# A change to a kernel

A Trainium2 kernel in raw Bass. Each change is traced through the code before it is run; then its result is given, and at the end why.

## The inputs

From the reference program:

~~~python
D_MODEL = 2048
BATCH = 1
SEQ = 256
DEPTH = 1
MEM_LEN = 256
XA_HEADS = 4
XA_HEAD_DIM = D_MODEL // XA_HEADS
MIX_WIDTH = D_MODEL
POOL_WIDTH = MIX_WIDTH // 2
POOL_WINDOWS = (2, 4, 8, 16)
POOL_GROUP = POOL_WIDTH // len(POOL_WINDOWS)
DN_HEAD_DIM = 128
DN_WIDTH = MIX_WIDTH - POOL_WIDTH
DN_HEADS = DN_WIDTH // DN_HEAD_DIM
DN_CONV = 4
DN_CHUNK = 64
IN_WIDTH = POOL_WIDTH + 4 * DN_WIDTH + 2 * DN_HEADS
D_FF = 256 * ((8 * D_MODEL // 3 + 255) // 256)
FFN_CONV = 3
EPS = 1e-6
HEAD_DIM = 128
MIX_WIDTH_2 = D_MODEL
NSA_HEADS = MIX_WIDTH_2 // 2 // HEAD_DIM
NSA_KV_GROUPS = 2
NSA_HPG = NSA_HEADS // NSA_KV_GROUPS
MOBA_HEADS = MIX_WIDTH_2 // 2 // HEAD_DIM
CMP_LEN = 32
CMP_STRIDE = 16
CMP_HIDDEN = HEAD_DIM
SEL_LEN = 64
SEL_TOPK = 16
WINDOW = 512
MOBA_BLOCK = 256
MOBA_TOPK = 3
D_FF_2 = 4 * D_MODEL
ROPE_THETA = 10000.0
NSA_Q_CHUNK = 64
MOBA_Q_CHUNK = 16
NSA_Q_W = NSA_HEADS * HEAD_DIM
NSA_KV_W = NSA_KV_GROUPS * HEAD_DIM
NSA_GATE_W = 3 * NSA_HEADS
def setup_inputs(seed=0):
    out = dict(first_inputs(seed))
    for name, value in second_inputs(seed + 1).items():
        if name != "x":
            out[name + "_2"] = value
    return out
def setup_inputs(seed=0):
    import zlib
    import numpy as np
    out = dict(_drawn_inputs(seed))
    spreads = {}
    factors = {'mix_norm_g': 3.356,
     'pool_scale': 4.976,
     'dn_norm_g': 6.804,
     'xa_norm_g': 8.0,
     'mem_norm_g': 8.0,
     'ffn_norm_g': 4.615,
     'ffn_conv_b': 8.0,
     'final_norm_g': 2.804,
     'b_ada_2': 3.421,
     'pre_norm_mix_2': 3.849,
     'post_norm_mix_2': 11.135,
     'cmp_k_pos_2': 8.0,
     'cmp_v_pos_2': 19.36,
     'pre_norm_ffn_2': 3.583,
     'post_norm_ffn_2': 12.682}
    for name, (base, spread) in spreads.items():
        noise = np.random.default_rng([zlib.crc32(name.encode()), seed]).standard_normal(out[name].shape)
        drawn = base * np.exp(spread * noise) if base else spread * noise
        out[name] = __import__('jax').numpy.asarray(drawn.astype(out[name].dtype))
    for name, factor in factors.items():
        out[name] = (out[name] * factor).astype(out[name].dtype)
    return out
~~~

## The kernel

This version passes the check below. Parts that the changes do not touch are left out, as marked.

~~~python
import numpy as np
from contextlib import ExitStack, contextmanager
import concourse.bass as bass
from concourse import mybir
F32 = mybir.dt.float32
F32R = mybir.dt.float32r
ALU = mybir.AluOpType
ACT = mybir.ActivationFunctionType
AX = mybir.AxisListType
P = 128
T = 256
NH = T // P
D = 2048
KT = D // P
# ... lines 15 to 22 left out
XA_D = 512
# ... lines 24 to 28 left out
UK = 4
# ... lines 30 to 36 left out
TAB_W = sum(w for _, w in TAB.values())
# ... lines 38 to 40 left out
    parts, at, n = [], {}, 0
# ... lines 42 to 44 left out
        at[name] = (n, a.shape[1])
# ... lines 46 to 82 left out
CONST, CAT = constant_table()
# ... lines 84 to 92 left out
        self.rank = {x[1:]: i for i, x in enumerate(g)}
# ... lines 94 to 123 left out
def program(nc, A, out):
    PH = plan()
    order = list(PH.values())
    with ExitStack() as ctx:
        sems = {}
        def S(name):
            if name not in sems:
                sems[name] = ctx.enter_context(nc.semaphore(name))
            return sems[name]
        def fixed(name, shape, dt=F32):
            return ctx.enter_context(nc.sbuf_tensor(name, shape, dt))
# ... lines 135 to 142 left out
        hhi = fixed("hhi", [P, KT, T], F32R)
        hlo = fixed("hlo", [P, KT, T], F32R)
        cst = fixed("cst", [P, CONST.shape[1]])
        tab = fixed("tab", [P, TAB_W])
# ... lines 147 to 150 left out
        gains = table("gains", KT)
# ... lines 152 to 182 left out
        TA = ctx.enter_context(nc.psum_tensor("TA", [P, 1024], F32))
        TB = ctx.enter_context(nc.psum_tensor("TB", [P, 1024], F32))
        def C(name, lo=0, n=None):
# ... lines 186 to 212 left out
        ar = Arena()
        p1 = ar("p1", [P, NH, IN_W])
        norm_at = ar.at
# ... lines 216 to 220 left out
        keys = ("KB", "KBT", "KT", "QT", "DT", "LT", "YY", "TT", "MT", "AA", "SQ")
        late = [ar(f"t{i}", [P, 8, P])[:, :, :] for i in range(8)]
        DN = [dict(zip(keys, rings + [flat8, rings[2], hd(0, 0)])),
              dict(zip(keys, late[0:7] + [hd(1, 0), late[7], late[2], late[2]]))]
        TG = [DN[0]["MT"], DN[1]["KBT"]]
        ar = Arena(); ar.at = norm_at
# ... lines 227 to 234 stand in the diff
        xq = kv[:, :, 0:D]
        xpr = [kv[:, 0, 1024 * i:1024 * i + 1024].rearrange("p (a b) -> p a b", b=T) for i in range(2)]
        xpT = [kv[:, 1, 1024 * i:1024 * i + 1024].rearrange("p (a b c) -> p a b c", b=4, c=P) for i in range(2)]
        ar = Arena(); ar.at = level(arena0 + 4 * NH * 2 * D)
        mhi = ar("mhi", [P, KT, T], F32R); mlo = ar("mlo", [P, KT, T], F32R)
        square = ar("square", [P, D])
# ... lines 241 to 243 left out
        ar = Arena(); ar.at = level(arena0)
        bhi = ar("bhi", [P, KT, T], F32R); blo = ar("blo", [P, KT, T], F32R)
        fhi = nc.alloc_sbuf_tensor_at("fhi", [P, 24, T], F32R, offset=hh0); flo = ar("flo", [P, 24, T], F32R)
        tok = [ar(f"tok{i}", [P, NH, 512]) for i in range(2)]
        ft = ar("ft", [P, 4, T]); fsg = ar("fsg", [P, 4, T])
        ar = Arena()
        xg = ar("xg", [P, NH, D]); fgb = ar("fgb", [P, D]); xn_f = ar("xn_f", [P, NH, D])
        fsums, fsum, fmean, froot, frs = beta, *(s16[0][:, 4 * i:4 * i + 4] for i in range(4))
        ar = Arena()
# ... lines 253 to 255 left out
        qTm = nc.alloc_sbuf_tensor_at("qTm", [P, 8, T], F32, offset=ring0 + 4096 * 2)
        kTm = nc.alloc_sbuf_tensor_at("kTm", [P, 8, T], F32, offset=ring0 + 4096 * (NRING + 2))
# ... lines 258 to 261 left out
        ar.at = cmp_at
        posT = ar("posT", [P, 2, 32]); w2c = ar("w2c", [P, 2, P]); hid = ar("hid", [P, 62])
        ar = Arena(); ar.at = scr2
# ... lines 265 to 267 left out
        ar = Arena(); ar.at = scr2 - 16384
        w1c = ar("w1c", [P, 32, P])
        ar = Arena()
# ... lines 271 to 273 left out
        ar = Arena()
        o3 = ar("o3", [P, NH, D]); osq = [o2, o3]
        ar.at = level(ar.at)
# ... lines 277 to 319 left out
        def cross_pe(pe, turn, last_queries):
# ... lines 321 to 342 left out
            def values(i):
                pT, h0 = cross_tiles(i)[1], CROSS[i][1]
                pe.wait_ge(*N("xatt", "c", i + 1))
                for j in range(2):
                    n = 2 * i + j
                    if n >= 2:
                        pe.wait_ge(*N("xatt", "lo", n - 1))
# ... lines 350 to 368 left out
        def cross_act(act, last_queries):
            def exps(i):
# ... lines 371 to 373 left out
                for j in range(2):
                    m = nc.scalar.activation(pr[:, j, :], GP[:, i, j * T:j * T + T], ACT.Exp, bias=nm[i % 2][:, j:j + 1],
                                             scale=XA_D ** -0.5, accum_out=sme[i % 2][:, j:j + 1])
# ... lines 377 to 381 left out
            def upper(n):
# ... lines 383 to 385 left out
                nc.scalar.copy(hhi[:, k:k + 4, hf * P:hf * P + P], v(TB, P)[:, 4 * (n % 2):4 * (n % 2) + 4, :]).then_inc(N("xatt", "hi")[0], 1)
# ... lines 387 to 401 left out
        def cross_dve(dve, link):
# ... lines 403 to 413 left out
            def lower(n):
                hf, h0 = CROSS[n // 2]
                k = 4 * (h0 + n % 2)
                dve.wait_ge(*N("xatt", "hi", n + 1))
                nc.vector.tensor_tensor(hlo[:, k:k + 4, hf * P:hf * P + P], v(TB, P)[:, 4 * (n % 2):4 * (n % 2) + 4, :],
                                        hhi[:, k:k + 4, hf * P:hf * P + P].bitcast(F32), ALU.subtract).then_inc(N("xatt", "lo")[0], 1)
# ... lines 420 to 481 left out
        def attention_pe(pe, turn, nm_, us, behind={}, ahead={}):
# ... lines 483 to 497 left out
            def values(i):
                nonlocal ngroup
                for gr in us[i]["groups"]:
                    pe.wait_ge(*N(nm_, "c", i + 1))
                    if ngroup >= 2:
                        pe.wait_ge(*N(nm_, "lo", ngroup - 1))
# ... lines 504 to 539 left out
        def attention_act(act, nm_, us, behind={}):
# ... lines 541 to 549 left out
            def upper(i):
                nonlocal ng
                for gr in us[i]["groups"]:
                    act.wait_ge(*N(nm_, "o", ng + 1))
                    t = slice(gr["hf"] * P, gr["hf"] * P + P)
                    nc.scalar.copy(hhi[:, gr["kt0"]:gr["kt0"] + 4, t], v(TB, P)[:, 4 * (ng % 2):4 * (ng % 2) + 4, :])\
                        .then_inc(N(nm_, "hi")[0], 1)
# ... lines 557 to 573 left out
        def attention_dve(dve, link, nm_, us):
            ng = 0
            def mask_max(i):
# ... lines 577 to 592 left out
                nc.vector.tensor_scalar(nm[i % 2], mx[i % 2], -u["scale"], None, ALU.mult).then_inc(N(nm_, "m")[0], 1)
# ... lines 594 to 607 left out
            def lower(i):
                nonlocal ng
                for gr in us[i]["groups"]:
                    dve.wait_ge(*N(nm_, "hi", ng + 1))
                    t = slice(gr["hf"] * P, gr["hf"] * P + P)
                    a = slice(gr["kt0"], gr["kt0"] + 4)
                    nc.vector.tensor_tensor(hlo[:, a, t], v(TB, P)[:, 4 * (ng % 2):4 * (ng % 2) + 4, :],
                                            hhi[:, a, t].bitcast(F32), ALU.subtract).then_inc(N(nm_, "lo")[0], 1)
# ... lines 616 to 630 left out
        later = [(qT2, 0, [0, 128, 256, 384], TA), (qT2, 4, [512, 640, 768, 896], TB),
                 (kT2, 0, [KV0 + 512, KV0 + 640, KV0 + 1024, KV0 + 1152], TA)]
        blocks = [(qTm, 0, [QM0 + P * i for i in range(4)], TA), (qTm, 4, [QM0 + P * i for i in range(4, 8)], TB),
                  (kTm, 0, [QM0 + 1024 + P * i for i in range(4)], TB), (kTm, 4, [QM0 + 1024 + P * i for i in range(4, 8)], TB)]
        def turn_in2(turn, nm_, part):
            _, _, cs, tp = part
            for f, c in enumerate(cs):
                for h in range(NH):
                    m = turn(tp[:, f * T + h * P:f * T + h * P + P], p2[:, h, c:c + P])
            m.then_inc(N(nm_, "t")[0], 1)
        def turn_in2_act(act, nm_, part, n):
            dst, a, _, tp = part
            act.wait_ge(*N(nm_, "t", n))
            nc.scalar.copy(dst[:, a:a + 4, :], v(tp, T)).then_inc(N(nm_, "c")[0], 1)
# ... lines 645 to 653 stand in the diff
            out = {at: list(fs) for at, fs in more.items()}
            for v_, f in table.items():
                t_, at = spot(v_)
# ... lines 657 to 660 left out
        def unit_source(q, it, b, u):
            n = q.name
            if n.startswith("wi"):
                return wsrc(A["w_in"], (2 * it + b) * 428 + wi_block(q) * 428, 428, 0, u)
            if n == "w_in2a":
                return wsrc(A["w_in_2"], (2 * it + b) * W2A, W2A, 0, u)
            if n in ("w_in2b", "w_in2c"):
                return wsrc(A["w_in_2"], NSA_W + (2 * it + b) * 512 + (2048 if n == "w_in2c" else 0), 512, 0, u)
            if n in ("w_oa", "w_ob"):
                return wsrc(A["w_o_2"], b * 512 + (1024 if n == "w_ob" else 0), 512, 0, u)
            if n in ("mix_out", "xkva", "xkvb", "xq", "xo"):
                w = A[{"mix_out": "w_mix_out", "xkva": "w_xkv", "xkvb": "w_xkv", "xq": "w_xq", "xo": "w_xo"}[n]]
                return wsrc(w, (2 * it + b) * 512 + (2048 if n == "xkvb" else 0), 512, 0, u)
            if n in ("ffn1a", "ffn1b"):
                return wsrc(A["w_gate" if b == 0 else "w_up"], (it + (6 if n == "ffn1b" else 0)) * 512, 512, 0, u)
            if n in ("down1a", "down1b"):
                return wsrc(A["w_down"], (q.nb * it + b) * 512, 512, 6 if n == "down1b" else 0, u)
            if n.startswith("up2"):
                return wsrc(A["w_up_2"], (2 * it + b) * 512 + 2048 * int(n[3:]), 512, 0, u)
            return wsrc(A["w_down_2"], (2 * it + b) * 512, 512, 4 * int(n[5:]), u)
        @block.sync
        def _(sp):
            def iteration(q, it, last_cols=False, slots=None):
                for j, (kind, b, u) in enumerate(q.seq):
                    if slots is not None and j not in slots:
                        continue
                    sp.wait_ge(S("unit_used"), (it * len(q.seq) + (q.unit0 + j - NSLOT + 1)) * 2 + CREDIT)
                    if kind == "a":
                        src = wsrc(A["w_ada_2"], (it + q.ada0) * 512, 512, 0, u)
                        dst = raw[j % NSLOT][:, :, :]
                    elif last_cols and b == 1:
                        src = wsrc(A["w_in_2"], NSA_W - W2A, W2A, 0, u)
                        dst = raw[j % NSLOT][:, :, 0:W2A]
                    else:
                        src = unit_source(q, it, b, u)
# ... lines 696 to 706 stand in the diff
            columns(2)
            iteration(order[0], 0, slots=[2])
            columns(3)
            iteration(order[0], 0, slots=range(3, len(order[0].seq)))
            with loop(sp, order[0].n - 1) as i:
                iteration(order[0], i + 1)
            for q in order[1:]:
                n = q.n - 1 if q.name == "w_in2a" else q.n
                with loop(sp, n) as it:
# ... lines 716 to 718 left out
            for b in range(4):
                sp.wait_ge(S("y_done"), b + 1)
                sp.dma_start(out[0, 0:P, 512 * b:512 * b + 512], x[:, 0, 512 * b:512 * b + 512]).then_inc(S("out_done"), 16)
        @block.gpsimd
        def _(g):
            link = Chain(g, S("pool_step"))
            def rope(c0, n, h):
# ... lines 726 to 730 left out
                g.tensor_tensor(rp[2][:, 0:n, :], x1, sn, ALU.mult)
                link(g.tensor_tensor(rp[3][:, 0:n, :], x2, cs, ALU.mult))
                g.tensor_tensor(x1, rp[0][:, 0:n, :], rp[1][:, 0:n, :], ALU.subtract)
# ... lines 734 to 740 stand in the diff
            g.dma_start(wpool[:, :, :, :], A["w_pool"]).then_inc(S("pool_in"), 16)
            for n in range(6):
                g.wait_ge(S("cv_s"), n + 1)
                cb = cbuf[n % 3][:, :, :]
                g.tensor_tensor(cb, cb, csg[:, :, :], ALU.mult).then_inc(S("cv_m"), 1)
            def joined(hf, e, level):
                a = slice(4 * e, 4 * e + 4)
# ... lines 748 to 766 left out
            def decayed(n):
                old, new = SW[(n + 1) % 2], SW[n % 2]
                hf, c = divmod(n, 2)
                for e in range(2):
                    a = slice(4 * e, 4 * e + 4)
# ... lines 772 to 788 left out
            gated(0)
            decayed(2)
            gated(1)
# ... lines 792 to 797 stand in the diff
            g.dma_start(fgb[:, :], A["final_norm_g"].partition_broadcast(P)).then_inc(S("fgb_in"), 16)
            g.wait_ge(S("norm_lo"), 40)
            for dst, name in ((posT[:, 0, :], "cmp_k_pos_2"), (posT[:, 1, :], "cmp_v_pos_2"),
                              (w2c[:, 0, :], "cmp_k_w2_2"), (w2c[:, 1, :], "cmp_v_w2_2")):
                g.dma_start(dst, A[name]).then_inc(S("cmp_in"), 16)
            g.dma_start(w1c[:, :, :], A["cmp_k_w1_2"]).then_inc(S("w1_in0"), 16)
# ... lines 804 to 814 left out
        def _(pe):
            def turn(dst, src, n=P):
                return pe.transpose(dst, src, ident[0:n, 0:n] if n != P else ident)
            def product(q, ahi, alo, ready, mid=None, end=None, first=None, points={}, halves=None):
                def last_units(it, b):
                    for h in range(NH):
                        t = slice(h * P, h * P + P)
                        o = GP[:, 2 * b + h, 0:q.width]
                        for u in (q.units - 2, q.units - 1):
                            for s in range(2):
                                pe.wait_ge(S("unit_used"), it * (2 * len(q.seq)) + 2 * (q.unit0 + q.seq.index(("g", b, u))) + s + 1 + CREDIT)
                                r = (q.rank[b, u] * 2 + s) % NRING
# ... lines 827 to 835 left out
                def iteration(it, late):
                    for b, u in q.rank:
# ... lines 838 to 845 left out
                        for s in range(2):
                            if b == 0 and halves:
                                pe.wait_ge(*halves(u, s))
# ... lines 849 to 851 left out
                            for k in range(2):
                                kt = u * UK + 2 * s + k
                                first, last = kt == 0, kt == q.units * UK - 1
                                for h in range(NH):
                                    t = slice(h * P, h * P + P)
                                    o = GP[:, 2 * (b % 2) + h, 0:q.width]
                                    pe.matmul(o, ahi[:, kt, t], whi[r][:, k, 0:q.width], start=first, stop=False)
# ... lines 859 to 865 left out
                        if (b, u) in points:
                            points[b, u]()
                        if isinstance(it, int) and (it, b, u) in points:
                            points[it, b, u]()
                    if q.ada:
# ... lines 871 to 874 left out
                        for j in range(4):
                            m = turn(TB[:, 512 + j * P:512 + (j + 1) * P], ada_acc[:, j * P:(j + 1) * P])
                        m.then_inc(S("ada_sum"), 1)
                if end or first:
                    iteration(0, first)
                    if q.n > 1:
                        with loop(pe, q.n - 1) as i:
                            iteration(i + 1, (lambda: end(i)) if end else None)
                    return (lambda: end(q.n - 1)) if end else None
# ... lines 884 to 914 stand in the diff
                    pe.wait_ge(S("evac1"), 2)
                    pe.wait_ge(S("pool_in"), 32)
                else:
                    pe.wait_ge(S("pool_mix"), i)
                for f in range(2):
                    for h in range(NH):
                        c = i * 256 + f * P
                        to = slice(P, T) if h else slice(0, P + 16)
                        m = pe.matmul(v(TB, T)[:, f, to], p1[:, h, c:c + P], pmat[:, i, h, to],
                                      start=(h == 0), stop=(h == 1), skip_group_check=True)
                m.then_inc(S("pool_m"), 1)
            def pool_out(i):
# ... lines 927 to 929 left out
                for f in range(2):
                    for k in range(2):
                        m = pe.matmul(TB[:, 512 + f * T:512 + (f + 1) * T], wpool[:, i, k, f * P:(f + 1) * P], mixT[:, k, :],
                                      start=(k == 0), stop=(k == 1), skip_group_check=True)
                m.then_inc(S("pool_y"), 1)
            def conv_turn(g):
# ... lines 936 to 940 left out
                for f in range(4):
                    for h in range(NH):
                        c = QKV + 512 * g + P * f
                        m = turn(v(TA, T)[:, f, h * P:h * P + P], p1[:, h, c:c + P])
                m.then_inc(S("cv_t"), 1)
            def conv_back(g):
# ... lines 947 to 951 left out
                back = TB if g < 5 else TA
                if g == 5:
                    pe.wait_ge(S("cv_c"), 6)
                for h in range(NH):
                    for f in range(4):
                        m = turn(back[:, h * 512 + f * P:h * 512 + f * P + P], cbuf[g % 3][:, f, h * P:h * P + P])
                m.then_inc(S("cv_b"), 1)
            todo = {0: [lambda: pool_mean(0)], 1: [lambda: conv_turn(0)], 2: [lambda: (pool_out(0), pool_mean(1))],
                    4: [lambda: (pool_out(1), pool_mean(2))], 5: [lambda: conv_turn(1)], 6: [lambda: (pool_out(2), pool_mean(3))],
# ... lines 961 to 968 stand in the diff
            def halves(hf):
                if hf:
                    return [GP[:, 2 * i:2 * i + 2, :].rearrange("p a (h b) -> p (a h) b", b=P) for i in range(2)]
                return v(TA, P), v(TB, P)
            AB = [halves(hf) for hf in range(NH)]
            pe.wait_ge(S("gp_g"), 1)
            pe.wait_ge(S("cst_in"), 16)
# ... lines 976 to 1073 left out
            for n in range(4):
# ... lines 1075 to 1077 left out
                both, other, r2 = AB[hf][c], AB[hf][1 - c], slice(64 - 64 * c, 128 - 64 * c)
# ... lines 1079 to 1100 left out
            def dn_turn():
                for hf in range(NH):
                    pe.wait_ge(S("dn_y"), hf + 1)
                    if hf:
                        pe.wait_ge(S("dn_oc"), 2)
                    for h in range(8):
                        m = turn(AB[0][hf][:, h, :], DN[hf]["MT"][:, h, :])
                    m.then_inc(S("dn_yt"), 1)
# ... lines 1109 to 1116 stand in the diff
            def key_turn(k):
                for g in (2 * k, 2 * k + 1):
                    if g >= 2:
                        pe.wait_ge(S("kx_c"), g - 1)
                    for j in range(2):
                        for h in range(NH):
                            m = turn(raw_bank(g)[:, j * T + h * P:j * T + h * P + P], kv[:, h, (2 * g + j) * P:(2 * g + j + 1) * P])
                    m.then_inc(S("kx_t"), 1)
            def query_turn(g):
# ... lines 1126 to 1132 left out
                for f in range(4):
                    for h in range(NH):
                        c = (4 * g + f) * P
                        m = turn((TB if g == 3 else TA)[:, f * T + h * P:f * T + h * P + P], kv[:, h, c:c + P])
                m.then_inc(N("qx", "t")[0], 1)
            product(PH["xq"], hhi, hlo, lambda u: (S("norm_lo"), 16 + 2 * u + 2),
                    first=lambda: pe.wait_ge(S("norm_lo"), 24), points={unit_of(k): lambda k=k: key_turn(k) for k in range(4)} |
                    {unit_of(v_): lambda g=g: query_turn(g) for g, v_ in enumerate((6, 10, 14))})
            cross_pe(pe, turn, lambda: query_turn(3))
            product(PH["xo"], hhi, hlo, lambda u: N("xatt", "lo", (3, 4, 7, 8)[u]), first=lambda: None,
                    points={unit_of(v_): lambda k=k: raw_turn(3, k) for k, v_ in enumerate((6, 7, 10, 11, 14, 15))})
# ... lines 1144 to 1166 left out
            rest = product(PH["ffn1a"], bhi, blo, lambda u: (S("norm_lo"), 24 + 2 * u + 2), ffn1_mid(ba), ffn1_end(ba),
                           points={(0, 0, 1): lambda: (raw_turn(3, 6), raw_turn(3, 7))})
# ... lines 1169 to 1171 left out
            def second_turn(i, g):
# ... lines 1173 to 1177 left out
                if g >= 6:
                    pe.wait_ge(S("norm_lo"), 32 + 8 * i + g - 5)
# ... lines 1180 to 1182 left out
                m.then_inc(S("norm_t"), 1)
            for g in range(6):
                second_turn(0, g)
            product(PH["w_in2a"], hhi, hlo, None, first=lambda: None, halves=lambda u, s: (S("norm_lo"), 32 + 2 * u + s + 1),
                    points={(0, 0, 0): lambda: (second_turn(0, 6), second_turn(0, 7))})
# ... lines 1188 to 1217 left out
            product(PH["w_in2b"], hhi, hlo, lambda u: (S("norm_lo"), 40), first=lambda: None,
                    points={(0, 0, 3): lambda: cmp_turn(0), (1, 0, 2): lambda: (cmp_second(0), cmp_turn(1))}
# ... lines 1220 to 1237 left out
            product(PH["w_in2c"], hhi, hlo, lambda u: (S("norm_lo"), 40),
                    points={(0, 0): lambda: cmp_first(1, 3), (0, 2): lambda: (cmp_second(1), later_turn(0)), (1, 0): lambda: later_turn(1), (1, 2): lambda: later_turn(2)})
# ... lines 1240 to 1251 left out
            product(PH["w_oa"], hhi, hlo, lambda u: N("natt", "lo", 8),
                    points={divmod(i + 1, 4): lambda i=i: gate_row(0, i) for i in range(4)})
# ... lines 1254 to 1269 left out
            for s in range(4):
                rest = product(PH[f"up2{s}"], hhi, hlo, lambda u: (S("norm_lo"), 48), up2_turn(s, 0), up2_turn(s, 1),
                               halves=None if s else (lambda u, s: (S("norm_lo"), 40 + 2 * u + s + 1)),
                               points={} if s else {(0, 0, 0): lambda: (second_turn(1, 6), second_turn(1, 7))})
                product(PH[f"down2{s}"], f2hi, f2lo, lambda u: (S("f2_lo"), 4 * s + u + 3), first=rest,
                        points={(0, *divmod(i + 1, 4)): lambda i=i: gate_row(1, i) for i in range(4)} if s == 2 else {})
        @block.scalar
        def _(act):
# ... lines 1278 to 1303 left out
            def phase(q, hooks, peel=False, last={}, ahead=True, head={}, lead=LEAD):
# ... lines 1305 to 1313 left out
                elif m:
                    with loop(act, m) as it:
                        body(q, it, (q, it + 1), hooks, lead)
                if not same:
                    both = {at: hooks.get(at, []) + last.get(at, []) for at in hooks.keys() | last.keys()}
# ... lines 1319 to 1326 stand in the diff
                    for e in range(2):
                        act.wait_ge(S(f"evac{e}"), 1 + PH[("mix_out", "xo")[s - 2]].ev1)
                for h in hs:
                    if 2 * s + h:
                        act.wait_ge(S("norm_ss"), 2 * s + h)
                    nc.scalar.activation(square[:, :], raws[s][0][:, h, :], ACT.Square, accum_out=(ss2 if s else ssm[0])[:, h:h + 1]).then_inc(S("norm_ss"), 1)
            def raw_root(s):
                act.wait_ge(S("norm_ms"), s + 1)
# ... lines 1335 to 1344 stand in the diff
                    def f(it):
                        e = b % 2
                        act.wait_ge(S("mm_done"), block_end(q, it, b) + NRING)
# ... lines 1348 to 1350 left out
                        if scale is not None:
                            act.wait_ge(S("raw_rs"), scale + 1)
                            for h in range(NH):
                                m = nc.scalar.activation(dst[:, h, bass.ds(col, q.width)], GP[:, 2 * e + h, 0:q.width], ACT.Copy,
                                                         scale=scale_of[scale][:, h:h + 1])
# ... lines 1356 to 1360 left out
            act.wait_ge(S("tab_in"), 16)
# ... lines 1362 to 1371 left out
            def gate_exps():
                act.wait_ge(S("gp_ax"), 1)
                nc.scalar.activation(zc, zb, ACT.Exp, scale=-1.0)
                nc.scalar.activation(ea, ea, ACT.Exp).then_inc(S("gp_e"), 1)
            def pool_mean(i):
# ... lines 1377 to 1379 left out
                nc.scalar.copy(mixT[:, :, :], v(TB, T)[:, 0:2, :]).then_inc(S("pool_mix"), 1)
# ... lines 1381 to 1397 left out
            def conv_store(g):
                act.wait_ge(S("cv_b"), g + 1)
                c = QKV + 512 * g
                nc.scalar.copy(p1[:, :, c:c + 512], v(TB if g < 5 else TA, 512)).then_inc(S("cv_e"), 1)
# ... lines 1402 to 1434 left out
            for step in ((0,), (1,), (2,), (3,)):
                for hf in range(NH):
                    for j in step:
# ... lines 1438 to 1443 left out
                        else:
                            nc.scalar.copy(DN[hf][("KT", "KBT", "QT")[j]], AB[hf][j % 2]).then_inc(S("dn_tc"), 1)
# ... lines 1446 to 1476 left out
            def out_upper(hf):
                act.wait_ge(S("dn_yt"), hf + 1)
                nc.scalar.copy(hhi[:, 8:16, hf * P:hf * P + P], AB[0][hf]).then_inc(S("dn_hi"), 1)
# ... lines 1480 to 1495 left out
            def key_copy(k):
                for g in (2 * k, 2 * k + 1):
                    act.wait_ge(S("kx_t"), g + 1)
                    nc.scalar.copy(kTx[:, 2 * g:2 * g + 2, :], raw_bank(g).rearrange("p (a b) -> p a b", b=T)).then_inc(S("kx_c"), 1)
            def query_copy(g):
                act.wait_ge(*N("qx", "t", g + 1))
                nc.scalar.copy(qTx[:, 4 * g:4 * g + 4, :], v(TB if g == 3 else TA, T)).then_inc(N("qx", "c")[0], 1)
# ... lines 1503 to 1506 left out
            def ffn1(q, fb0):
# ... lines 1508 to 1515 left out
                def gate(it):
                    act.wait_ge(S("f1_tg"), it + fb0 + 1)
                    act.wait_ge(S("f1_lo"), it + fb0 + 1)
                    for f in range(4):
                        c = 16 * (it + fb0) + 4 * f
                        m = nc.scalar.activation(ft[:, f, :], v(TA, T)[:, f, :], ACT.Identity,
                                                 scale=ffn_w[:, bass.ds(c + 2, 1)], bias=ffn_w[:, bass.ds(c + 3, 1)])
# ... lines 1523 to 1556 left out
            def second_scaled(i, k):
                X, xn, r = seconds[i][0:3]
# ... lines 1559 to 1561 left out
            def second_upper(i, g):
                act.wait_ge(S("norm_f"), 8 * i + g + 1)
                nc.scalar.copy(hhi[:, 2 * g:2 * g + 2, :], fbx[g % 2].rearrange("p (a b) -> p a b", b=T)).then_inc(S("norm_hi"), 1)
# ... lines 1565 to 1581 left out
            def cmp_copy(j):
# ... lines 1583 to 1585 left out
                nc.scalar.copy(kTc, v(TA, T)[:, 0:2, :]).then_inc(S("cmp_kt"), 1)
# ... lines 1587 to 1589 left out
            def cmp_out(j):
                act.wait_ge(S("cmp_o"), j + 1)
                if j == 0:
                    nc.scalar.copy(kcT, TB[:, 0:30].rearrange("p (a b) -> p a b", b=15)).then_inc(S("cmp_oc"), 1)
                else:
                    nc.scalar.copy(vc, TB[0:CMP_N, 0:256].rearrange("p (a b) -> p a b", b=P)).then_inc(S("cmp_oc"), 1)
            def at(n, f):
                return lambda it: f() if it == n else None
            def cmp_weights():
                act.wait_ge(S("cmp_hid"), 1)
                act.dma_start(w1c[:, :, :], A["cmp_v_w1_2"]).then_inc(S("w1_in1"), 16)
# ... lines 1601 to 1616 left out
            def gate_copy(n, i):
                act.wait_ge(S("gate_mm"), 4 * n + i + 1)
                nc.scalar.copy(gpb[n][:, 512 * i:512 * i + 512], TA[:, 512 * (i % 2):512 * (i % 2) + 512]).then_inc(S("gpb"), 1)
# ... lines 1620 to 1659 left out
            def up2(q, s):
# ... lines 1661 to 1665 left out
                def square(e):
                    def f(it):
                        act.wait_ge(S(f"f2_t{e}"), it + 2 * s + 1)
                        act.wait_ge(S("f2_lo"), 2 * it + 4 * s + e + 1)
                        nc.scalar.activation(fq2[e][:, :, :], v((TA, TB)[e], T), ACT.Square).then_inc(S(f"f2_q{e}"), 1)
# ... lines 1671 to 1691 left out
        def _(dve):
# ... lines 1693 to 1719 left out
            def body(q, it, nxt, hooks, lead=LEAD):
# ... lines 1721 to 1730 left out
                def ada_out():
                    dve.wait_ge(S("ada_sum"), it + q.ada0 + 2)
                    nc.vector.tensor_reduce(mod[:, bass.ds(4 * (it + q.ada0), 4)], v(TB, P)[:, 4:8, :], AX.X, ALU.add).then_inc(S("ada_read"), 1)
# ... lines 1734 to 1742 left out
            def phase(q, hooks, peel=False, links=0, last={}, ahead=True, head={}, lead=LEAD):
# ... lines 1744 to 1754 left out
                elif m:
# ... lines 1756 to 1761 left out
            def raw_mean(s):
                dve.wait_ge(S("norm_ss"), 2 * s + 2)
                nc.vector.tensor_scalar(ms2 if s else ssm[1], ss2 if s else ssm[0], 1.0 / D, EPS, ALU.mult, ALU.add).then_inc(S("norm_ms"), 1)
            def raw_scale(s):
                dve.wait_ge(S("norm_rt"), s + 1)
                nc.vector.reciprocal(scale_of[s], rt2 if s else ssm[2]).then_inc(S("raw_rs"), 1)
            def raw_lower(s, k):
                n = 8 * s + k
# ... lines 1770 to 1776 stand in the diff
                return {v_: (lambda k=k: raw_lower(s, k)) for k, v_ in enumerate(spots)}
            def add_to_x(q):
                def hook(b):
# ... lines 1780 to 1785 left out
                return {q.rank[b, q.units - 1] + 1 + LEAD: [hook(b)] for b in range(q.nb)}
# ... lines 1787 to 1789 left out
            dve.wait_ge(S("tab_in"), 16)
# ... lines 1791 to 1849 left out
            dve.wait_ge(S("cst_in"), 16)
# ... lines 1851 to 1890 left out
            def level(lv, which):
                for hf in range(NH):
                    X = DN[hf][which]
                    for e in range(2):
                        a = slice(4 * e, 4 * e + 4)
                        dve.wait_ge(S("lv_z"), lv * 4 + (2 * hf + e + 5))
                        TTo(X[:, a, :], X[:, a, :], AB[hf][0][:, a, :], ALU.subtract).then_inc(S("lv_u"), 1)
# ... lines 1898 to 1949 left out
            def out_lower():
                for hf in range(NH):
                    t = slice(hf * P, hf * P + P)
                    dve.wait_ge(S("dn_hi"), hf + 1)
                    TTo(hlo[:, 8:16, t], AB[0][hf], hhi[:, 8:16, t].bitcast(F32), ALU.subtract).then_inc(S("dn_lo"), 1)
# ... lines 1955 to 1962 left out
            def ffn1(q, fb0):
# ... lines 1964 to 1975 left out
                def up(it):
                    dve.wait_ge(S("f1_tu"), it + fb0 + 1)
                    TTo(ft[:, :, :], v(TB, T), ft[:, :, :], ALU.mult).then_inc(S("f1_f"), 1)
# ... lines 1979 to 1992 left out
            def final_gain(b):
# ... lines 1994 to 1996 left out
                c = slice(512 * b, 512 * b + 512)
# ... lines 1998 to 2000 left out
            def last_block(it):
                dve.wait_ge(S("mm_done"), block_end(PH["down1b"], it, 3) + NRING)
                c = slice(1536, 2048)
# ... lines 2004 to 2017 left out
            link(nc.vector.tensor_reduce(fsum, fsums.rearrange("p (a b) -> p a b", b=4), AX.X, ALU.add))
            link(nc.vector.tensor_scalar(fmean[:, 0:2], fsum[:, 0:2], 1.0 / D, EPS, ALU.mult, ALU.add))
            link(nc.vector.tensor_scalar(fmean[:, 2:4], fsum[:, 2:4], 1.0 / D, None, ALU.mult))
# ... lines 2021 to 2024 left out
            def second_scale(i):
                X, xn, r = seconds[i][0:3]
                for h in range(NH):
# ... lines 2028 to 2034 stand in the diff
                for j in range(2):
                    kt = 2 * g + j
                    m = nc.vector.tensor_scalar(fbx[g % 2][:, j * T:j * T + T], second_bank[g][:, j * T:j * T + T], gains[:, gain, kt:kt + 1],
                                                shifts[:, shift, kt:kt + 1], ALU.mult, ALU.add)
                m.then_inc(S("norm_f"), 1)
            def second_lower(i, g):
                dve.wait_ge(S("norm_hi"), 32 + 8 * i + g + 1)
                a = slice(2 * g, 2 * g + 2)
                TTo(hlo[:, a, :], fbx[g % 2].rearrange("p (a b) -> p a b", b=T), hhi[:, a, :].bitcast(F32), ALU.subtract).then_inc(S("norm_lo"), 1)
# ... lines 2044 to 2066 left out
            def cmp_silu(j):
# ... lines 2068 to 2071 left out
                nc.vector.tensor_scalar(hid[:, 0:30], TA[:, 512:542], hid[:, 30:31], None, ALU.add).then_inc(S("cmp_hb"), 1)
# ... lines 2073 to 2100 left out
            def post_mean(n):
                dve.wait_ge(S("norm_ss"), (31, 46)[n])
                link(nc.vector.tensor_reduce(osum, beta[:, 0:8].rearrange("p (a b) -> p a b", b=4), AX.X, ALU.add))
                nc.vector.tensor_scalar(omean, osum, 1.0 / D, EPS, ALU.mult, ALU.add).then_inc(S("norm_ms"), 1)
# ... lines 2105 to 2130 left out
            nc.vector.tensor_scalar(xmean, xsum, 1.0 / D, EPS, ALU.mult, ALU.add).then_inc(S("norm_ms"), 1)
# ... lines 2132 to 2173 left out
            for h in range(NH):
# ... lines 2175 to 2179 left out
                nc.vector.tensor_scalar(omean[:, one], osum[:, one], 1.0 / D, EPS, ALU.mult, ALU.add).then_inc(S("norm_ms"), 1)
# ... lines 2181 to 2191 left out
def kernel(**inputs):
# ... lines 2193 to 2195 left out
    arrays, A = {}, {}
    def give(name, a):
        a = np.ascontiguousarray(a)
        arrays["in_" + name] = a
        A[name] = nc.dram_tensor("in_" + name, a.shape, F32, kind="ExternalInput").ap()
    for name, how in _INS.items():
        a = np.asarray(inputs[name])
        if how == "m":
            a = a.reshape(a.shape[-2], a.shape[-1])
        if name == "w_in":
            a = np.concatenate([a[:, 0:1024], a[:, 5120:5136], a[:, 1024:5120]], 1)
        elif how == "c":
            a = a.reshape(-1, P).T
        elif how == "v":
            a = a.reshape(-1)
        give(name, a)
    def column(name):
        return np.asarray(inputs[name]).reshape(-1, P).T
    def across(name):
        return np.broadcast_to(np.asarray(inputs[name]).reshape(1, -1), (P, np.asarray(inputs[name]).size))
    ffn = np.concatenate([np.asarray(inputs["ffn_conv_w"]).reshape(3, FF1 // P, P), np.asarray(inputs["ffn_conv_b"]).reshape(1, FF1 // P, P)])
    rows = {"gains": [column(n) for n in ("mix_norm_g", "xa_norm_g", "mem_norm_g", "ffn_norm_g", "pre_norm_mix_2", "pre_norm_ffn_2")],
            "post_gain": [column(n) for n in ("post_norm_mix_2", "post_norm_ffn_2")],
            "conv_w": [np.asarray(inputs["dn_conv_w"]).reshape(4, 24, P).transpose(2, 1, 0).reshape(P, 96)],
            "ffn_w": [ffn.transpose(2, 1, 0).reshape(P, -1)], "pool_s": [column("pool_scale")], "b_ada": [column("b_ada_2")],
            "cvec": [column("c_2")], "dtb": [across("dn_dt_bias")], "ea": [across("dn_a_log")], "ngb": [across("dn_norm_g")]}
    give("tables", np.concatenate([a for n in TAB for a in rows[n]], 1))
    give("w_pool", np.asarray(inputs["w_pool"]).reshape(4, 2, P, 256).transpose(2, 0, 1, 3))
    for n in ("cmp_k_", "cmp_v_"):
# ... lines 2225 to 2230 stand in the diff
    program(nc, A, out)
    return run(nc, [arrays], core_ids=[0]).results[0]["out_0"]
~~~

## The check

Each version is built for the chip and then run in the instruction-level simulator with its race detector on. The run must end, and the outputs must be finite and agree with the reference within bounds. A version can fail by a data race, a semaphore race, a deadlock, NaN or inf, wrong values, a read of memory that it has not written, or a refusal by the build. The simulator fills memory that was never written with NaN and refuses most reads of bytes that still belong to an earlier tile.

## Change 1, to the kernel above

~~~diff
--- before.py
+++ after.py
@@ -227,8 +227,9 @@
         pmat = ar("pmat", [P, 4, NH, T]); wpool = ar("wpool", [P, 4, 2, T])
         mixT = ar("mixT", [P, 2, T])
         cbuf = [ar(f"cbuf{i}", [P, 4, T]) for i in range(3)]; csg = ar("csg", [P, 4, T])
+        xT = nc.alloc_sbuf_tensor_at("xT", [P, KT, T], F32, offset=norm_at + 4096)
         ar = Arena()
-        xn = ar("xn", [P, NH, D])
+        memT = ar("memT", [P, KT, T])
         memt = ar("memt", [P, NH, D])
         ar = Arena()
         kv = ar("kv", [P, NH, 2 * D]); kTx = ar("kTx", [P, KT, T]); qTx = ar("qTx", [P, KT, T])
@@ -645,9 +646,12 @@
         raws = [(x, 0, hhi, hlo), (memt, 2, mhi, mlo), (x, 1, hhi, hlo), (x, 3, bhi, blo)]
         seconds = [(xg, xn_f, frs[:, 2:4], 4, 0), (x, xn_p, xrs, 5, 1)]
         second_bank = [TA[:, 0:512], TA[:, 512:1024], TB[:, 0:512], GP[:, 3, :], GP[:, 2, :], TB[:, 512:1024], TA[:, 0:512], TA[:, 512:1024]]
-        def raw_bank(n, s=None):
-            t = TB if s == 0 and n % 4 >= 2 else TA
-            return t[:, 512 * (n % 2):512 * (n % 2) + 512]
+        def raw_bank(n):
+            return TA[:, 512 * (n % 2):512 * (n % 2) + 512]
+        def raw_part(s, k, j):
+            if s < 2:
+                return (xT, memT)[s][:, 2 * k + j, :]
+            return raw_bank(k)[:, j * T:j * T + T]
         def spot(v):
             return (v // 8, v % 8 + 1) if v % 8 >= LEAD else (v // 8 - 1, v % 8 + 9)
         def hooked(table, more={}):
@@ -696,11 +700,10 @@
                         dst = raw[j % NSLOT][:, :, 0:q.width]
                     sp.dma_start(dst, src).then_inc(S(f"raw_in{j % NSLOT}"), 16)
             def columns(k):
-                c = slice(512 * k, 512 * k + 512)
-                sp.dma_start(x[:, :, c], A["x"][0].rearrange("(h p) d -> p h d", p=P)[:, :, c]).then_inc(S(f"x_in{k}"), 16)
+                a = slice(4 * k, 4 * k + 4)
+                sp.dma_start(xT[:, a, :], A["x_t"][:, a, :]).then_inc(S(f"x_in{k}"), 16)
+            sp.dma_start(tab[:, :], A["tables"]).then_inc(S("tab_in"), 16)
             columns(0)
-            sp.dma_start(cst[:, 0:2 * P], A["const"][:, 0:2 * P]).then_inc(S("early_in"), 16)
-            sp.dma_start(tab[:, :], A["tables"]).then_inc(S("tab_in"), 16)
             iteration(order[0], 0, slots=[0])
             columns(1)
             iteration(order[0], 0, slots=[1])
@@ -734,7 +737,8 @@
                 link(g.tensor_tensor(x2, rp[3][:, 0:n, :], rp[2][:, 0:n, :], ALU.add))
             for k in range(4):
                 g.wait_ge(S(f"x_in{k}"), 16)
-            g.dma_start(cst[:, 2 * P:], A["const"][:, 2 * P:]).then_inc(S("cst_in"), 16)
+            g.dma_start(x[:, :, :], A["x"][0].rearrange("(h p) d -> p h d", p=P)).then_inc(S("x_rows"), 16)
+            g.dma_start(cst[:, :], A["const"]).then_inc(S("cst_in"), 16)
             for e in range(2):
                 g.wait_ge(S(f"evac{e}"), 2)
             g.dma_start(pmat[:, :, :, :].rearrange("p a b c -> p (a b c)"), A["pool_mats"]).then_inc(S("pool_in"), 16)
@@ -792,6 +796,7 @@
             gated_out(0)
             gated_out(1)
             g.wait_ge(S("dn_lo"), 2)
+            g.dma_start(memT[:, :, :], A["mem_t"]).then_inc(S("mem_t_in"), 16)
             g.dma_start(memt[:, :, :], A["mem"].rearrange("b (h p) d -> p (b h) d", p=P)).then_inc(S("mem_in"), 16)
             for e in range(2):
                 g.wait_ge(S(f"evac{e}"), 1 + PH["ffn1b"].ev1)
@@ -884,31 +889,20 @@
                 with loop(pe, q.n) as it:
                     iteration(it, None)
             def raw_turn(s, k):
-                n = 8 * s + k
+                n = 8 * (s - 2) + k
                 X = raws[s][0]
-                if s == 0:
-                    pe.wait_ge(S(f"x_in{k // 2}"), 16)
-                elif s == 1:
-                    pe.wait_ge(S("mem_in"), 16)
-                elif s == 2:
+                if s == 2:
                     pe.wait_ge(S("evac0"), 1 + PH["mix_out"].ev1)
                     pe.wait_ge(S("evac1"), 1 + PH["mix_out"].ev1)
                 else:
                     pe.wait_ge(S(f"evac{k // 2 % 2}"), 2 + PH["xo"].ev0 + k // 4)
-                if s == 0:
-                    if k >= 4:
-                        pe.wait_ge(S("norm_lo"), k - 3)
-                else:
-                    pe.wait_ge(S("norm_lo"), n - 1)
+                pe.wait_ge(S("norm_lo"), n + 15)
                 for j in range(2):
                     for h in range(NH):
-                        m = turn(raw_bank(n, s)[:, j * T + h * P:j * T + h * P + P], X[:, h, (2 * k + j) * P:(2 * k + j + 1) * P])
+                        m = turn(raw_bank(n)[:, j * T + h * P:j * T + h * P + P], X[:, h, (2 * k + j) * P:(2 * k + j + 1) * P])
                 m.then_inc(S("norm_t"), 1)
             def unit_of(v):
                 return v // 8, v % 8 // 4, v % 4
-            pe.wait_ge(S("early_in"), 16)
-            for k in range(4):
-                raw_turn(0, k)
             def pool_mean(i):
                 if i == 0:
                     pe.wait_ge(S("evac0"), 3)
@@ -961,8 +955,7 @@
                     8: [lambda: pool_out(3)], 10: [lambda: conv_back(0)], 13: [lambda: (conv_back(1), conv_turn(2))],
                     17: [lambda: conv_turn(3)], 20: [lambda: conv_back(2)], 21: [lambda: conv_turn(4)], 24: [lambda: conv_back(3)],
                     25: [lambda: conv_turn(5)], 28: [lambda: conv_back(4)]}
-            product(PH["wi0"], hhi, hlo, None, first=lambda: None, halves=lambda u, s: (S("norm_lo"), 2 * u + s + 1),
-                    points={(0, 0, 0): lambda: [raw_turn(0, k) for k in range(4, 8)]})
+            product(PH["wi0"], hhi, hlo, None, first=lambda: None, halves=lambda u, s: (S("norm_lo"), 2 * u + s + 1))
             for k in range(4):
                 product(PH[f"wi{k + 1}"], hhi, hlo, lambda u: (S("norm_lo"), 8),
                         points={divmod(at - 8 * k, 4): fs[0] for at, fs in todo.items() if at // 8 == k})
@@ -1109,8 +1102,7 @@
             pe.wait_ge(S("pool_lo"), 2)
             pe.wait_ge(S("dn_oc"), 3)
             product(PH["mix_out"], hhi, hlo, lambda u: (S("dn_lo"), 2) if u >= 2 else (S("pool_lo"), 2),
-                    first=lambda: None, points={(0, 0, 1): dn_turn} | {((6 + k) // 8, *list(PH["mix_out"].rank)[(6 + k) % 8]): lambda k=k: raw_turn(1, k)
-                                                                       for k in range(8)})
+                    first=lambda: None, points={(0, 0, 1): dn_turn})
             product(PH["xkva"], mhi, mlo, lambda u: (S("norm_lo"), 8 + 2 * u + 2))
             product(PH["xkvb"], mhi, mlo, lambda u: (S("norm_lo"), 16),
                     first=lambda: None, points={unit_of(2 * k): lambda k=k: raw_turn(2, k) for k in range(8)})
@@ -1319,8 +1311,7 @@
                     body(q, q.n - 1, (nq, 0) if nq is not None else None, both, lead)
             def raw_square(s, hs=(0, 1)):
                 if s == 0:
-                    for k in range(4):
-                        act.wait_ge(S(f"x_in{k}"), 16)
+                    act.wait_ge(S("x_rows"), 16)
                 elif s == 1:
                     act.wait_ge(S("mem_in"), 16)
                 else:
@@ -1335,10 +1326,15 @@
                 nc.scalar.activation(rt2 if s else ssm[2], ms2 if s else ssm[1], ACT.Sqrt).then_inc(S("norm_rt"), 1)
             def raw_upper(s, k):
                 n = 8 * s + k
-                act.wait_ge(S("norm_t"), n + 1)
+                if s == 0:
+                    act.wait_ge(S(f"x_in{k // 2}"), 16)
+                elif s == 1:
+                    act.wait_ge(S("mem_t_in"), 16)
+                else:
+                    act.wait_ge(S("norm_t"), n - 15)
                 _, g_, hi, _ = raws[s]
                 for j in range(2):
-                    m = nc.scalar.activation(hi[:, 2 * k + j, :], raw_bank(n, s)[:, j * T:j * T + T], ACT.Copy, scale=gains[:, g_, 2 * k + j:2 * k + j + 1])
+                    m = nc.scalar.activation(hi[:, 2 * k + j, :], raw_part(s, k, j), ACT.Copy, scale=gains[:, g_, 2 * k + j:2 * k + j + 1])
                 m.then_inc(S("norm_hi"), 1)
             def store(q, dst, base=0, lastcol=None, scale=None):
                 def hook(b):
@@ -1770,7 +1766,7 @@
                 dve.wait_ge(S("norm_hi"), n + 1)
                 _, g_, hi, lo = raws[s]
                 for j in range(2):
-                    m = nc.vector.scalar_tensor_tensor(lo[:, 2 * k + j, :], raw_bank(n, s)[:, j * T:j * T + T], gains[:, g_, 2 * k + j:2 * k + j + 1],
+                    m = nc.vector.scalar_tensor_tensor(lo[:, 2 * k + j, :], raw_part(s, k, j), gains[:, g_, 2 * k + j:2 * k + j + 1],
                                                        hi[:, 2 * k + j, :].bitcast(F32), ALU.mult, ALU.subtract)
                 m.then_inc(S("norm_lo"), 1)
             def lowers(s, spots):
@@ -2028,7 +2024,7 @@
                     m = nc.vector.tensor_scalar(xn[:, h, 0:512], X[:, h, 0:512], r[:, h:h + 1], None, ALU.mult)
                 m.then_inc(S("p2_x0"), 1)
             def second_full(i, g):
-                dve.wait_ge(S("norm_t"), 32 + 8 * i + g + 1)
+                dve.wait_ge(S("norm_t"), 16 + 8 * i + g + 1)
                 if 8 * i + g >= 2:
                     dve.wait_ge(S("norm_lo"), 32 + 8 * i + g - 1)
                 gain, shift = seconds[i][3:5]
@@ -2225,6 +2221,8 @@
         give(n + "pos_2", np.asarray(inputs[n + "pos_2"]).reshape(32, P).T)
         give(n + "w1_2", np.asarray(inputs[n + "w1_2"]).reshape(32, P, P).transpose(1, 0, 2))
         give(n + "w2_2", np.asarray(inputs[n + "w2_2"]).reshape(P, P))
+    for name in ("x", "mem"):
+        give(name + "_t", np.asarray(inputs[name])[0].T.reshape(KT, P, T).transpose(1, 0, 2))
     give("const", CONST)
     give("pool_mats", pooling_table())
     out = nc.dram_tensor("out_0", (1, T, D), F32, kind="ExternalOutput").ap()
~~~

### Trace

**Step 1. Hunks, in order.**
- Layout: new `xT` [P,16,256] at `norm_at + 4096`. `memT` replaces `xn` in the arena, both 16384 bytes per partition.
- Helpers: `raw_bank` loses its TB case. `raw_part` picks `xT`, `memT` or TA.
- Sync: `columns(k)` loads `xT`, still on `x_in{k}`. The `tab` load moves first. The early load of `cst[:, 0:2P]` on `early_in` goes.
- Gpsimd: row-major `x` on `x_rows`, the whole of `cst` on `cst_in`, and `memT` on `mem_t_in`.
- PE: `raw_turn` for s=0 and s=1 goes, along with `early_in`. The calls in wi0 and mix_out go.
- ACT: `raw_square(0)` waits `x_rows`. `raw_upper` gets new waits and sources.
- DVE: `raw_lower` gets a new source. `second_full` counts from 16.
- Host: `x_t` and `mem_t` are given.

**Step 2. Host layout.** `np.asarray(...)[0].T` is [2048,256]. The reshape gives [16,128,256] and the transpose [128,16,256]. Element [p,kt,t] is x[t,128kt+p], which is what the transposes produced. `a = 4k..4k+3` covers `raw_part(0, 2k..2k+1, j)`, matching the wait on `x_in{k // 2}`.

**Step 3. Does `xT` hit live bytes?** `p1` holds 2*5136*4 = 41088 bytes (twelve blocks of 428), so `xT` spans arena0+45184 to +61568. `square` follows `mhi` and `mlo`, at or above arena0+65536, so `raw_square(0)` stays clear. If the Arena packs in order, `xT` overlaps the later half of `pmat`, all of `wpool`, `mixT` and part of `cbuf0`. The gpsimd loads of `pmat` and `wpool` follow `g.wait_ge(S(f"evac{e}"), 2)`. An evacuation needs a finished product, which needs `norm_lo` 8, the last read of `xT`. That chain orders the overwrite. Lines 216-220 are left out, so anything placed there is unseen.

**Step 4. `x` rows.** The DMA is issued after the four `x_in` waits. `raw_square(0)` waits `x_rows` 16. DVE reaches later uses of `x` through `norm_ss`, incremented by that ACT instruction. The old ACT code also waited for all four `x_in`, and the new DMA depends only on those, so the printed waits close no cycle.

**Step 5. `memT`.** It is loaded after `dn_lo` 2 onto bytes 0..16383 of the arena, old `p1` h=0 data. DVE's `out_lower` waits `dn_hi`, ACT's copy waits `dn_yt`, and PE issues that after its pool and convolution reads. The load lies behind the printed readers. Overwriting by `kv` needs xkva products, whose last unit waits `norm_lo` 16, so `raw_lower(1,7)` has finished. `mhi` is now written after `mem_t_in`, which is behind `dn_lo` 2 as well. The DMA does not depend on any raw_upper(1) instruction, so that wait can be met.

**Step 6. Counts.**
- `raw_turn(2,0)`: n=0, waits `norm_lo` 15; the old value was 16-1=15.
- `raw_turn(2,7)`: 22 in both versions.
- `raw_turn(3,6)`: n=14, waits 29; the old value was 30-1=29.
- `raw_upper(2,0)` waits `norm_t` 16-15=1, and `raw_upper(3,7)` waits 31-15=16.
- `second_full(0,0)` waits 17, and `second_full(1,7)` waits 32.

`norm_hi` and `norm_lo` still count s=0 and s=1, so `32 + 8 * i` there stays right. The parity of `raw_bank(n)` is unchanged because 16 is even.

**Step 7. Operands.** ScalarE Copy with a [P,1] scale from SBUF is legal. The `scalar_tensor_tensor` inputs all start at partition 0, so no quadrant mismatch arises. `gains` is covered by `tab_in` waits on ACT and DVE.

**Step 8. What did the removed `pe.wait_ge(S("early_in"), 16)` cover?** Every PE transpose reads `ident`: `pe.transpose(dst, src, ... else ident)`. Its table columns formerly arrived under `early_in`, with the remainder under `cst_in`. Now all of `cst` arrives only under `cst_in`. The printed PE wait for it, `pe.wait_ge(S("cst_in"), 16)`, stands after the `AB` definition, behind products wi0 to wi4.

Before that wait, `todo` runs `conv_turn(0)` at 1, that is at point (0,1) of wi1, with `m = turn(v(TA, T)[:, f, h * P:h * P + P], p1[:, h, c:c + P])`. Later come `conv_back(0)` at 10 and the rest through 28. Any phase with `q.ada` also transposes `ada_acc`.

**Step 9. Does another wait order the `cst` write before that read?** `pool_mean(0)` at point 0 waits `pool_in` 32. Those DMAs are issued from gpsimd after the `cst` DMA, but gpsimd never waits `cst_in` in between. The Trainium skill's DMA page says that two DMAs through the same engine or queue are not ordered in their writes, and that the completion semaphore is the ordering available. Thus `pool_in` 32 does not state that `cst` has landed.

`x_rows` belongs to a different DMA. The printed DVE `cst_in` wait, at line 1849 or later, comes after its early section, and no printed PE wait before `conv_turn(0)` carries it across. Lines 936-940 and 871-874 are left out; a `cst_in` wait there would close the gap. The diff adds none, and the former code had no need of one while `early_in` covered the identity.

**Step 10. How would it appear?** In time, `cst` is requested early and the transposes run after the wi0 product, so the bytes probably are there and NaN is unlikely. The access pair is still unordered: a DMA write of `cst` against a PE read of `ident`. A detector that credited a queue with finishing its DMAs in order could accept `conv_turn(0)` through `pool_in`, which leaves some chance of a pass.

**Step 11. Weighing.** Counts, layouts and the `xT`/`memT` overlays close on printed lines. The fault that remains is the lost ordering for the identity matrix, met at the first transpose, no later than `conv_turn(0)` in wi1. The forecast is a data race on `cst`.

Verdict before the run: it fails with a data race (chance of passing: 36 in 100).

### Result

The version passed the check. It also gave the right result on a Trainium2 chip.

## Why change 1 passed

A near version failed with a data race:

~~~text
RaceCondition: Single-core race (core 0)
WRITE(square_23_81) without proper synchronization with prior op READ(xT_73) which is DVE instruction #13, but this WRITE is only synchronized with DVE instructions through #12.
Prior Instruction I-18744 : DVE TensorScalarPtr wait:S[norm_hi]>=5 out=[dt.float32r@hlo_set+2048:[[4096, 128], [1, 256]]] in=[dt.float32@xT_73_set+2048:[[4096, 128], [1, 256]], dt.float32@tab_set+8:[[664, 128], [1, 1]], dt.float32@hhi_set+2048:[[4096, 128], [1, 256]]] op0=AluOpType.mult reverse0=False op1=AluOpType.subtract reverse1=False apply_transpose=False is_tensor_scalar_addr=False is_scalar_tensor_tensor=True is_tensor_tensor_scan=False negate_second_output=False 
[cut]
~~~

From that version to this one:

~~~diff
--- before.py
+++ after.py
@@ -228,5 +228,5 @@
         mixT = ar("mixT", [P, 2, T])
         cbuf = [ar(f"cbuf{i}", [P, 4, T]) for i in range(3)]; csg = ar("csg", [P, 4, T])
-        xT = nc.alloc_sbuf_tensor_at("xT", [P, KT, T], F32, offset=ar.at - 4 * KT * T)
+        xT = nc.alloc_sbuf_tensor_at("xT", [P, KT, T], F32, offset=norm_at + 4096)
         ar = Arena()
         memT = ar("memT", [P, KT, T])
~~~

The easiest place to break was the overlay of `xT`. ACT writes `square` in `raw_square(0)` after a wait on `x_rows`, while DVE may still read `xT` in `raw_lower(0, k)`. No printed wait orders that write behind those reads, so the addresses must be disjoint.

Taking the arena's start as 0, `p1` ends at 41088 and `square` occupies 66016 to 74208. The line `offset=norm_at + 4096` puts `xT` at 45184 to 61568, which is clear. The near version's `offset=ar.at - 4 * KT * T` gives 75904 - 16384 = 59520, so `xT` ran to 75904 across all of `square`. Its message names that pair: the read at `xT_73_set+2048` is slice 8, `raw_lower(0, 4)`, at byte 67712, with `wait:S[norm_hi]>=5`.

The new overlap with `pmat`, `wpool`, `mixT` and `cbuf0` is ordered for the gpsimd loads by the `evac0`/`evac1` waits, behind a product that needs `norm_lo` 8. The deciding rule comes from the message: a compute engine's write over the same bytes needs synchronization with every earlier read by another compute engine.

The trace in hindsight. Step 9 went wrong. It concluded that "`pool_in` 32 does not state that `cst` has landed", from the rule that DMAs on one queue are unordered. The same DMA page of the Trainium skill says more. An SWDGE DMA has all 16 engines post the increment, and each increment lands only after every earlier write from that engine.

`cst` and both `pool_in` DMAs are issued from gpsimd in that order, so the full `pool_in` 32 likely implies the `cst` writes landed. `pool_mean(0)` waits for it on PE before `conv_turn(0)`. That is an inference; no run isolates it, and whether the checker uses this rule is not shown. Any transpose of `ada_acc` before that wait is a separate place that the printed lines do not settle.

Step 8 read the printed waits correctly. Steps 10 and 11 repeated the conclusion of step 9, calling the access pair unordered and forecasting a data race on `cst`, and the checker reported none. Step 3 did separate `xT` from `square`, but stated no reason why separation was required.

To carry over. When a buffer is overlaid at a computed offset, add up its byte range against every buffer written while its last readers may still run. When a DMA wait is removed, check whether a later gpsimd DMA's full count, posted by all 16 engines, already covers the earlier one.
